# A change to a kernel

A Trainium2 kernel in Tile. Each change is traced through the code before it is run; then its result is given, and at the end why.

## The inputs

From the reference program:

~~~python
D_MODEL = 1024
BATCH = 1
SEQ = 1024
DEPTH = 1
CHUNK = 64
HEAD_SIZE = 64
D_RWKV = D_MODEL
N_RWKV_HEADS = D_RWKV // HEAD_SIZE
D_CONV = D_MODEL
CONV_WIDTH = 31
D_DECAY_LORA = 64
D_AAA_LORA = 64
D_GATE_LORA = 128
D_FF = 4 * D_MODEL
N_BRANCHES = 2
RMS_EPS = 1e-6
LN_EPS = 1e-5
GN_EPS = 64e-5
DECAY_OFFSET = 0.5
COL_RKV = 3 * D_RWKV
COL_GLU = 2 * D_CONV
COL_GATE = N_BRANCHES * D_MODEL
IN_COLS = COL_RKV + COL_GLU + COL_GATE
kernel_name = "hybrid_rwkv7_conformer_gated_block"
_drawn_inputs = setup_inputs
def setup_inputs(seed: int = 0) -> dict:
    key = jax.random.key(seed)
    ks = iter(jax.random.split(key, 40))
    L = DEPTH
    f32 = jnp.float32
    def nrm(shape, scale):
        return jax.random.normal(next(ks), shape, f32) * scale
    def unif(shape, lo, hi):
        return jax.random.uniform(next(ks), shape, f32, minval=lo, maxval=hi)
    return {
        "x": nrm((BATCH, SEQ, D_MODEL), 1.0),
        "norm_mix_g": 1.0 + nrm((L, D_MODEL), 0.05),
        "w_in": nrm((L, D_MODEL, IN_COLS), D_MODEL ** -0.5),
        "b_gate": nrm((L, COL_GATE), 0.1),
        "mu_rkv": unif((L, COL_RKV), 0.0, 1.0),
        "mu_lora": unif((L, 3, D_MODEL), 0.0, 1.0),
        "decay_w0": unif((L, D_RWKV), -3.0, 2.0),
        "decay_w1": nrm((L, D_MODEL, D_DECAY_LORA), D_MODEL ** -0.5),
        "decay_w2": nrm((L, D_DECAY_LORA, D_RWKV), 0.1),
        "aaa_a0": nrm((L, D_RWKV), 0.1),
        "aaa_a1": nrm((L, D_MODEL, D_AAA_LORA), D_MODEL ** -0.5),
        "aaa_a2": nrm((L, D_AAA_LORA, D_RWKV), 0.5 * D_AAA_LORA ** -0.5),
        "gate_g1": nrm((L, D_MODEL, D_GATE_LORA), D_MODEL ** -0.5),
        "gate_g2": nrm((L, D_GATE_LORA, D_RWKV), D_GATE_LORA ** -0.5),
        "k_k": 0.85 + nrm((L, D_RWKV), 0.05),
        "k_a": 1.0 + nrm((L, D_RWKV), 0.05),
        "r_k": nrm((L, N_RWKV_HEADS, HEAD_SIZE), 0.1),
        "ln_x_g": 1.0 + nrm((L, D_RWKV), 0.05),
        "ln_x_b": nrm((L, D_RWKV), 0.02),
        "w_rwkv_proj": nrm((L, D_RWKV, D_MODEL), D_RWKV ** -0.5),
        "conv_w": nrm((L, CONV_WIDTH, D_CONV), CONV_WIDTH ** -0.5),
        "conv_b": nrm((L, D_CONV), 0.02),
        "conv_ln_g": 1.0 + nrm((L, D_CONV), 0.05),
        "conv_ln_b": nrm((L, D_CONV), 0.02),
        "w_conv_proj": nrm((L, D_CONV, D_MODEL), D_CONV ** -0.5),
        "w_out": nrm((L, D_MODEL, D_MODEL), D_MODEL ** -0.5),
        "norm_ff_g": 1.0 + nrm((L, D_MODEL), 0.05),
        "w_ff1": nrm((L, D_MODEL, D_FF), D_MODEL ** -0.5),
        "w_ff2": nrm((L, D_FF, D_MODEL), 0.5 * D_FF ** -0.5),
        "norm_final_g": 1.0 + nrm((D_MODEL,), 0.05),
    }
def setup_inputs(seed=0):
    import zlib
    import numpy as np
    out = dict(_drawn_inputs(seed))
    spreads = {}
    factors = {'b_gate': 3.61,
     'aaa_a0': 4.065,
     'k_k': 46.693,
     'k_a': 3.643,
     'ln_x_g': 4.235,
     'ln_x_b': 8.0,
     'conv_b': 4.549,
     'conv_ln_g': 3.055,
     'conv_ln_b': 8.0,
     'norm_ff_g': 3.24}
    for name, (base, spread) in spreads.items():
        noise = np.random.default_rng([zlib.crc32(name.encode()), seed]).standard_normal(out[name].shape)
        drawn = base * np.exp(spread * noise) if base else spread * noise
        out[name] = __import__('jax').numpy.asarray(drawn.astype(out[name].dtype))
    for name, factor in factors.items():
        out[name] = (out[name] * factor).astype(out[name].dtype)
    return out
~~~

## The kernel

This version passes the check below. Parts that the changes do not touch are left out, as marked.

~~~python
import math
from contextlib import ExitStack
import numpy as np
import concourse.bass as bass
import concourse.tile as tile
from concourse import mybir
from concourse._compat import with_exitstack
F32 = mybir.dt.float32
F32R = mybir.dt.float32r
AF = mybir.ActivationFunctionType
ALU = mybir.AluOpType
PSUM = bass.MemoryType.PSUM
DRAM = bass.MemoryType.DRAM
P = 128
T = 1024
NK = 8
SEG = 512
NSEG = 2
NCH = 8
CW = 31
TICK = 1850.0
GAP = 2000.0
DSHARE = 0.95
NT = 24
W_LB = 2
W_XZ = 2
N_SUB = 2
TRACE = True
KAPPA = math.exp(-0.5)
LN2 = math.log(2.0)
RMS_EPS = 1e-6
LN_EPS = 1e-5
GN_EPS = 64e-5
VEC_NAMES = [
# ... lines 35 to 37 left out
VOFF = {n: 8 * i for i, n in enumerate(VEC_NAMES)}
NVEC = 8 * len(VEC_NAMES)
C_GM = 0
C_SM = C_GM + 128
C_M16 = C_SM + SEG
C_ID = C_M16 + 64
C_ON = C_ID + 128
NCONST = C_ON + 128
C_BO = NCONST
def make_consts():
    c = np.zeros((P, NCONST + 128), np.float32)
    r = np.arange(P)[:, None]
    s = r % 64
    t = np.arange(64)[None, :]
    c[:, C_GM : C_GM + 64] = s < t
    c[:, C_GM + 64 : C_GM + 128] = s <= t
    c[:, C_SM : C_SM + SEG] = (np.arange(SEG) % 64 != 0)[None, :]
    c[:, C_M16 : C_M16 + 64] = (s // 32 == t // 32) & (t // 16 == s // 16 + 1)
    j = np.arange(P)[None, :]
    c[:, C_ID : C_ID + P] = r == j
    c[:, C_BO : C_BO + P] = r // 64 == j // 64
# ... lines 59 to 61 left out
def tile_hybrid_block(ctx: ExitStack, tc: tile.TileContext, xT, win, wap, wcp, wop, wf1, wf2,
                      vec, convw, wa1, g1, w2a2, g2, consts, eye16, out, dbg=None):
    nc = tc.nc
    sync = nc.sync
    class Ordered:
        def __init__(self, engine, price, on):
            self.engine = engine
            self.price = price
            self.on = on
            self.last = None
            self.work = 0.0
        def __getattr__(self, name):
            f = getattr(self.engine, name)
            def issue(*a, **k):
                ins = f(*a, **k)
                self.work += self.price(*a, **k)
                if self.on:
                    if self.last is not None:
                        tc.add_manual_dep(ins.ins, self.last.name, mybir.DependencyInfo(
                            mybir.DependencyClass.NoSync, mybir.DependencyReason.DATA), reason="order")
                    self.last = ins.ins
                else:
                    self.last = None
                return ins
            return issue
    def width(ap):
        return math.prod(ap.shape[1:])
    def mm_price(o, l, r, **k):
        n = width(r) / 2.4
        if r.dtype == F32:
            n *= 2 if l.shape[0] <= 64 and width(l) <= 64 else 4
        return n
    def ew_price(*a, **k):
        return 60 + width(k["out"] if "out" in k else a[0]) / 0.96
    pe = Ordered(nc.tensor, mm_price, True)
    dve = Ordered(nc.vector, ew_price, False)
    act = Ordered(nc.scalar, ew_price, False)
    pool = Ordered(nc.gpsimd, ew_price, False)
    cp = ctx.enter_context(tc.tile_pool(name="cp", bufs=1))
    big = ctx.enter_context(tc.tile_pool(name="big", bufs=2))
    wp = ctx.enter_context(tc.tile_pool(name="wp", bufs=2))
    gp = ctx.enter_context(tc.tile_pool(name="gp", bufs=3, space=PSUM))
    lp = ctx.enter_context(tc.tile_pool(name="lp", bufs=1, space=PSUM))
    mp = ctx.enter_context(tc.tile_pool(name="mp", bufs=2, space=PSUM))
    chp = ctx.enter_context(tc.tile_pool(name="chp", bufs=1, space=PSUM))
    op = ctx.enter_context(tc.tile_pool(name="op", bufs=1, space=PSUM))
    dr = ctx.enter_context(tc.tile_pool(name="dr", bufs=1, space=DRAM))
    def dtile(name, shape):
        return dr.tile(shape, F32, tag=name, name=name)
# ... lines 111 to 116 left out
    al_d = [dtile(f"al_d{i}", [P, T]) for i in range(NK)]
    bn_d = [dtile(f"bn_d{i}", [P, T]) for i in range(NK)]
    tg_d = dtile("tg_d", [P, T])
    NSCR = 2
# ... lines 121 to 123 left out
    cst = cp.tile([P, NCONST], F32, tag="cst", name="cst")
    vt = cp.tile([P, NVEC], F32, tag="vt", name="vt")
    cw = cp.tile([P, NK, CW], F32, tag="cw", name="cw")
    nps = ExitStack()
    np_ = nps.enter_context(tc.tile_pool(name="np", bufs=1))
    xt = np_.tile([P, NK, T], F32, tag="xt", name="xt")
    for kt in range(NK):
        sync.dma_start(xt[:, kt, 0:SEG], xT[kt * P : (kt + 1) * P, 0:SEG])
    sync.dma_start(cst, consts[:, 0:NCONST])
    bones = np_.tile([P, P], F32, tag="bones", name="bones")
    sync.dma_start(bones, consts[:, C_BO : C_BO + P])
    sync.dma_start(vt, vec)
    for kt in range(NK):
# ... lines 137 to 143 left out
    bias = cp.tile([P, 2], F32, tag="bias", name="bias")
    pool.memset(bias[:, 0:1], GN_EPS)
    pool.memset(bias[:, 1:2], math.log(256.0))
    bonr = cp.tile([P, P], F32R, tag="bonr", name="bonr")
    act.activation(bonr, bones, AF.Copy)
    def v(n, i):
        return vt[:, VOFF[n] + i : VOFF[n] + i + 1]
    drv = {}
    def derive(name, src, n, s1, s2):
        t = cp.tile([P, n], F32, tag=name, name=name)
        dve.tensor_scalar(out=t, in0=vt[:, VOFF[src] : VOFF[src] + n], scalar1=s1, scalar2=s2,
                          op0=ALU.mult, op1=ALU.add)
        drv[name] = t
# ... lines 157 to 164 left out
    derive("hclb", "clb", 8, 0.5, 0.0)
    dve.tensor_scalar(out=cw, in0=cw, scalar1=0.5, scalar2=None, op0=ALU.mult)
    derive("ncb", "cb", 8, -1.0, 0.0)
    cws = cp.tile([P, NK, 16], F32, tag="cws", name="cws")
# ... lines 169 to 171 left out
    def dv(n, i):
        return drv[n][:, i : i + 1]
    def gev(name):
        return wp.tile([P, SEG], F32, tag="gev", name=name)
    nload = [0]
    def load_weight(src):
        raw = wp.tile([P, 4, P], F32, tag="raw", name="raw")
        sync.dma_start(raw, src)
        def halve():
            hi = wp.tile([P, 4, P], F32R, tag="whi", name="whi")
            lo = wp.tile([P, 4, P], F32R, tag="wlo", name="wlo")
            act.activation(hi, raw, AF.Copy)
            eng = pool if nload[0] % 2 else dve
            nload[0] += 1
            eng.tensor_tensor(out=lo, in0=raw, in1=hi.bitcast(F32), op=ALU.subtract)
            return hi, lo
        return halve
    def split(hi, lo, src, eng=None):
        act.activation(hi, src, AF.Copy)
        (eng or dve).tensor_tensor(out=lo, in0=src, in1=hi.bitcast(F32), op=ALU.subtract)
    WAIT = "wait"
    def stream(pick):
        after = []
        def halves():
            while True:
                u = pick()
                if u is None:
                    return
                if u is WAIT:
                    yield WAIT, None, None
                elif callable(u):
                    yield u, None, None
                else:
                    for kh in range(2):
                        yield u, kh, load_weight(u[0][:, 4 * kh : 4 * kh + 4, :])
        def follow():
            todo = after[:]
            after.clear()
            for f in todo:
                g = f()
                if g is not None:
                    after.append(g)
        ahead = halves()
        q = []
        def fetch():
            while len(q) < 2 and not (q and q[-1][0] is WAIT):
                e = next(ahead, None)
                if e is None:
                    return
                q.append(list(e) + [None])
        def halve_next():
            if q and q[0][1] is not None and q[0][3] is None:
                q[0][3] = q[0][2]()
        fetch()
        while True:
# ... lines 227 to 244 left out
            if kh == 0:
                ps = {s: gp.tile([P, SEG], F32, tag="g", name="g") for s in segs}
# ... lines 247 to 263 left out
    def run(units):
        todo = list(units)
        for _ in stream(lambda: todo.pop(0) if todo else None):
            pass
    def gemm(wsrc, rhs, evac, segs=(0, 1)):
        run([(wsrc, rhs, evac, segs)])
    def wview(w, m):
        return w[m].rearrange("p (k c) -> p k c", c=P)
    def rms_scale(acc, eps):
        ps = lp.tile([P, SEG], F32, tag="l", name="l")
        pe.matmul(ps, ones, acc, start=True, stop=True)
        rs = acc
        dve.tensor_scalar(out=rs, in0=ps, scalar1=eps, scalar2=None, op0=ALU.add)
        act.activation(rs, rs, AF.Ln)
        act.activation(rs, rs, AF.Exp, scale=-0.5)
        return rs
    TP = T + 2
    hhi = big.tile([P, NK, TP], F32R, tag="big", name="hhi")
    hlo = big.tile([P, NK, TP], F32R, tag="big", name="hlo")
    with nps:
        zc = np_.tile([P, NK, 2], F32, tag="zc", name="zc")
        zd = np_.tile([P, 520], F32, tag="zd", name="zd")
# ... lines 286 to 289 left out
        for s in range(NSEG):
            sl = slice(s * SEG, (s + 1) * SEG)
            acc = np_.tile([P, SEG], F32, tag="acc", name="acc", bufs=2)
            for kt in range(NK):
                sq = np_.tile([P, SEG], F32, tag="sq", name="sq", bufs=3)
# ... lines 295 to 300 left out
            for kt in range(NK):
                h = np_.tile([P, SEG], F32, tag="h", name="h", bufs=3)
# ... lines 303 to 308 left out
    def hrhs(kt, s):
        a = 1 + s * SEG
        return hhi[:, kt, a : a + SEG], hlo[:, kt, a : a + SEG]
    H0, H1 = slice(0, 64), slice(64, 128)
    with ExitStack() as st:
        sp = st.enter_context(tc.tile_pool(name="sp", bufs=1))
        tp = st.enter_context(tc.tile_pool(name="tp", bufs=5))
        rp = st.enter_context(tc.tile_pool(name="rp", bufs=3))
        qp = st.enter_context(tc.tile_pool(name="qp", bufs=4))
        def t2k(name):
            return tp.tile([P, SEG], F32, tag="t2k", name=name)
        def lps():
            return lp.tile([P, SEG], F32, tag="l", name="l")
        def ch(ap):
            return ap.rearrange("p (c t) -> p c t", t=64)
        def lora1(wsrc, mus, ncols, evac):
            ps = [gp.tile([P, SEG], F32, tag="g", name="g") for _ in range(NSEG)]
            for kh in range(2):
                raw = wp.tile([P, 4, P], F32, tag="raw", name="raw")
                sync.dma_start(raw, wsrc[:, 4 * kh : 4 * kh + 4, :])
                for cur in (True, False):
# ... lines 330 to 337 left out
                    whi = wp.tile([P, 4, P], F32R, tag="whi", name="whi")
                    wlo = wp.tile([P, 4, P], F32R, tag="wlo", name="wlo")
# ... lines 340 to 353 left out
        def zt(tag, name, dt=F32R):
            return [qp.tile([P, SEG], dt, tag=tag, name=f"{name}{i}") for i in range(NSEG)]
        def decay_and_a():
# ... lines 357 to 359 left out
            for tgt, src, hi, lo in ((sw, w2a2[0:64], H0, H1), (sa, w2a2[64:128], H1, H0)):
                for i in range(NSEG):
                    cs = slice(i * SEG, (i + 1) * SEG)
                    raw = qp.tile([P, SEG], F32, tag="pl", name="zraw")
                    sync.dma_start(raw[H0], src[:, cs])
                    sync.dma_start(raw[H1], src[:, cs])
                    full = qp.tile([P, SEG], F32R, tag="mr", name="zfull")
# ... lines 367 to 369 left out
            def ev(s, ps):
                act.activation(xw[s][H0], ps[H0], AF.Tanh)
                act.activation(xw[s][H1], ps[H1], AF.Copy)
                for r1, own, other in ((r1w, H0, H1), (r1a, H1, H0)):
                    act.activation(r1[s][own], xw[s][own], AF.Copy)
                    act.activation(r1[s][other], xw[s][own], AF.Copy)
                    dve.tensor_tensor(out=r2[s][own], in0=xw[s][own], in1=r1[s].bitcast(F32)[own],
                                      op=ALU.subtract)
            yield from lora1(wa1, [(0, 0), (1, 64)], 64, ev)
            ZA.append((sw, sa, r1w, r1a, r2))
        ZA = []
        def second_layer(_):
            sw, sa, r1w, r1a, r2 = ZA[0]
            for p in range(NK):
                i, cs = p // 4, slice((p % 4) * P, (p % 4 + 1) * P)
                for s in range(NSEG):
                    sl = slice(s * SEG, (s + 1) * SEG)
                    pss = []
                    for wt_, r1, own in ((sw, r1w, H0), (sa, r1a, H1)):
                        ps = mp.tile([P, SEG], F32, tag="m", name="za")
                        pe.matmul(ps, wt_[i][:, cs], r1[s], start=True, stop=False)
                        pe.matmul(ps, wt_[i][own, cs], r2[s][own], start=False, stop=True)
                        pss.append(ps)
                    yield
                    for ps, nm, dst in zip(pss, ("hw0", "ha0"), (z_d, al_d)):
                        t = qp.tile([P, SEG], F32, tag="pr", name="za")
                        act.activation(t, ps, AF.Tanh, bias=dv(nm, p), scale=0.5)
                        if dst is z_d:
                            dve.tensor_scalar(out=t, in0=t, scalar1=0.5, scalar2=0.5, op0=ALU.mult, op1=ALU.add)
                        sync.dma_start(dst[p][:, sl], t)
        def gate_lora():
            def ev(s, ps):
                t = gev("xg")
                act.activation(t, ps, AF.Tanh, scale=0.5)
                dve.tensor_scalar(out=t, in0=t, scalar1=0.5, scalar2=0.5, op0=ALU.mult, op1=ALU.add)
                sync.dma_start(tg_d[:, s * SEG : (s + 1) * SEG], t)
            yield from lora1(g1, [(2, 0)], 128, ev)
        RKV = {}
        def u_rkv(p, which):
            base = "rkv".index(which)
            last = sp.tile([P, 1], F32, tag="last", name="last", bufs=2)
            def evac(s, ps):
                sh = sp.tile([P, SEG + 1], F32, tag="sh", name="sh")
                if s == 0:
                    dve.memset(sh[:, 0:1], 0.0)
                else:
                    dve.tensor_copy(sh[:, 0:1], last)
                act.activation(sh[:, 1 : SEG + 1], ps, AF.Copy, scale=v("mur", 8 * base + p))
                def rest():
                    t = rp.tile([P, SEG], F32, tag=which, name=which)
                    dve.scalar_tensor_tensor(out=t, in0=ps, scalar=dv("omu", 8 * base + p),
                                             in1=sh[:, 0:SEG], op0=ALU.mult, op1=ALU.add)
                    if s == 0:
                        dve.tensor_copy(last, sh[:, SEG : SEG + 1])
                    RKV[which, NSEG * p + s] = t
                return lambda: rest
            return (wview(win, 8 * base + p), hrhs, evac, (0, 1))
        D = {}
        def parts(src):
            hi = sp.tile([P, SEG], F32R, tag="hsh", name="hsh")
            act.activation(hi, src, AF.Copy)
            lo = sp.tile([P, SEG], F32R, tag="hsl", name="hsl")
            return src, hi, lo
        def parts_lo(src, hi, lo):
            pool.tensor_tensor(out=lo, in0=src, in1=hi.bitcast(F32), op=ALU.subtract)
        def headsum(src, hi, lo):
            ps = lps()
            pe.matmul(ps, bonr, hi, start=True, stop=False)
            pe.matmul(ps, bonr, lo, start=False, stop=True)
            return ps
        def prep(i):
            p, s = divmod(i, NSEG)
            sl = slice(s * SEG, (s + 1) * SEG)
            need("k", i)
            E = D[i] = {"q": [{}, {}]}
# ... lines 445 to 447 left out
            sync.dma_start(ta, al_d[p][:, sl])
            sq = t2k("sq")
            act.activation(sq, k, AF.Square, scale=v("kk", p))
            yield
            hs = parts(sq)
            wt = sp.tile([P, NCH, 65], F32, tag="wt", name="wt")
            pool.memset(wt[:, :, 0:1], 1.0)
            yield
            parts_lo(*hs)
# ... lines 457 to 465 left out
            yield
            rn = sq
            dve.tensor_scalar(out=rn, in0=ps, scalar1=1e-24, scalar2=65536.0, op0=ALU.max, op1=ALU.mult)
            wc = E["wc"] = sp.tile([P, NCH, 1], F32, tag="wc", name="wc", bufs=3)
            pool.tensor_copy(wc, wt[:, :, 64:65])
            yield
            act.activation(rn, rn, AF.Ln)
# ... lines 473 to 482 left out
            bk = E["bk"] = sp.tile([P, NCH, 2, 64], F32, tag="bk", name="bk")
# ... lines 484 to 488 left out
            dve.tensor_tensor(out=k2, in0=k, in1=ta, op=ALU.mult)
            done.add(("k", i))
            rkk = t2k("rkk")
            dve.scalar_tensor_tensor(out=rkk, in0=r, scalar=v("rk", p), in1=k2, op0=ALU.mult, op1=ALU.mult)
# ... lines 493 to 495 left out
            def probe(q):
                qs = slice(4 * q, 4 * q + 4)
                pr = E["q"][q]["pr"] = qp.tile([P, 4, 2, 64], F32, tag="pr", name="pr")
                dve.tensor_tensor(out=pr[:, :, 0, :], in0=ch(kk)[:, qs, :], in1=wt[:, qs, 0:64], op=ALU.mult)
                dve.tensor_tensor(out=pr[:, :, 1, :], in0=ch(r)[:, qs, :], in1=wt[:, qs, 1:65], op=ALU.mult)
# ... lines 501 to 508 left out
            need("v", i)
            bn = rkk
            dve.tensor_tensor(out=bn, in0=ps, in1=RKV["v", i], op=ALU.mult)
            yield
            sync.dma_start(bn_d[p][:, sl], bn)
        def v_tm(i):
            vv = RKV["v", i]
            pv = mp.tile([P, 4, P], F32, tag="m", name="pv")
            for w in range(4):
                pe.transpose(pv[:, w, :], vv[:, w * P : (w + 1) * P], ident)
            done.add(("v", i))
            yield
            for q in range(2):
                sav = qp.tile([P, 4, P], F32, tag="sav", name="sav")
                stv = qp.tile([P, 2, 4, 64], F32, tag="stv", name="stv")
# ... lines 524 to 530 left out
                D[i]["q"][q].update(sav=sav, stv=stv)
                if i % NSEG == 0 and q == 0:
                    pool.memset(stv[0:64, 0, 0, :], 0.0)
                    pool.memset(stv[64:128, 1, 0, :], 0.0)
                yield
        def front(i, q):
            E = D[i]
            bk, Q = E["bk"], E["q"][q]
            if q == 1:
                E["probe"](1)
                done.add(("r", i))
            pt = mp.tile([P, 4, P], F32, tag="m", name="pt")
            for j in range(4):
# ... lines 544 to 546 left out
            bkt = Q["bkt"] = qp.tile([P, 4, P], F32, tag="bkt", name="bkt")
            act.activation(bkt, pt, AF.Copy)
            pl = Q["pl"] = qp.tile([P, 2, 4, 64], F32, tag="pl", name="pl")
            act.activation(pl[0:64, 0], pr[0:64, :, 0, :], AF.Copy)
            act.activation(pl[64:128, 1], pr[64:128, :, 0, :], AF.Copy)
            if q == 0:
                E["lt"] = sp.tile([P, NCH, 64], F32, tag="lt", name="lt")
            lt = E["lt"]
            if q == 1:
                yield
            mr = Q["mr"] = qp.tile([P, 2, 4, 64], F32, tag="mr", name="mr")
            qs = slice(4 * q, 4 * q + 4)
            def mk(a, rows):
                return gm[rows, a : a + 1, :].to_broadcast([rows.stop - rows.start, 4, 64])
            for h in range(2):
                rows = slice(64 * h, 64 * h + 64)
                pg = mp.tile([P, 4, P], F32, tag="m", name="pg")
# ... lines 564 to 566 left out
                yield
                act.activation(lt[rows, qs, :], pg[H0, :, 0:64], AF.Copy)
                dst = pl[H1, 0] if h == 0 else pl[H0, 1]
                dve.tensor_tensor(out=dst, in0=pg[H1, :, 0:64], in1=mk(0, H1), op=ALU.mult)
                dve.tensor_tensor(out=mr[:, h], in0=pg[:, :, 64:128], in1=mk(1, slice(0, 128)), op=ALU.mult)
        def front0(i):
            yield from front(i, 0)
        def front1(i):
            yield from front(i, 1)
        def invert(i):
            E = D[i]
            lt = E["lt"]
            sl_, sx, sz = scr_l[i % NSCR], scr_x[i % NSCR], scr_z[i % NSCR]
            def mat(d, h):
                return d.rearrange("(c h r) -> h c r", h=2, r=4160)[h][:, 0:4096].rearrange(
                    "c (s t) -> s c t", t=64)
            def blk(d):
                return d.rearrange("(q r) -> q r", r=1040)[:, 0:1024].rearrange(
                    "q (s t) -> q s t", t=64)[:, :, 0:16]
            xb = sp.tile([64, 16, 16], F32, tag="xb", name="xb")
            sync.dma_start(xb, eye16)
            for h in range(2):
                sync.dma_start(mat(sl_, h), lt[64 * h : 64 * h + 64])
            lm = sp.tile([P, NCH, 64], F32, tag="lm", name="lm")
            yield
            dve.tensor_tensor(out=lm, in0=lt, in1=m16.unsqueeze(1).to_broadcast([P, NCH, 64]), op=ALU.mult)
            lb = sp.tile([64, 16, 16], F32, tag="lb", name="lb")
            sync.dma_start(lb, blk(sl_))
            for _ in range(W_LB):
                yield
            tmp = sp.tile([64, 16, 16], F32, tag="tmpb", name="tmpb")
            for j in range(15):
                nr, ncol = 15 - j, j + 1
                lcol = lb[:, j, j + 1 : 16].unsqueeze(2).to_broadcast([64, nr, ncol])
                xrow = xb[:, j : j + 1, 0:ncol].to_broadcast([64, nr, ncol])
                pool.tensor_tensor(out=tmp[:, 0:nr, 0:ncol], in0=lcol, in1=xrow, op=ALU.mult)
                pool.tensor_tensor(out=xb[:, j + 1 : 16, 0:ncol], in0=xb[:, j + 1 : 16, 0:ncol],
                                   in1=tmp[:, 0:nr, 0:ncol], op=ALU.add)
                if j % N_SUB == N_SUB - 1:
                    yield
            zb = lb
            pool.tensor_copy(zb, xb.rearrange("q a b -> q b a"))
            sync.dma_start(blk(sx), xb)
            yield
            sync.dma_start(blk(sz), zb)
            xz = sp.tile([P, 2, NCH, 64], F32, tag="xz", name="xz")
# ... lines 613 to 624 left out
            px = mp.tile([P, NCH, 32], F32, tag="m", name="px")
            for c in range(NCH):
                for r in TOPS:
                    pe.matmul(px[r, c, :], z0[r, c, 0:32], t1[r, c, 0:32], start=True, stop=True)
# ... lines 629 to 632 left out
            z2 = E["z"] = sp.tile([P, NCH, 64], F32, tag="z2", name="z2", bufs=2)
            dve.tensor_tensor(out=z2, in0=z0, in1=pz, op=ALU.add)
            yield
            pt = mp.tile([P, NCH, 32], F32, tag="m", name="pt2")
            for c in range(NCH):
                for r, b in zip(TOPS, BOTS):
                    pe.matmul(pt[b, c, :], lt[r, c, 32:64], x0[r, c, 0:32], start=True, stop=True)
            t2 = t1[:, :, 0:32]
            for b in BOTS:
                act.activation(t2[b], pt[b], AF.Copy)
            yield
            pz2 = mp.tile([P, NCH, 32], F32, tag="m", name="pz2")
            for c in range(NCH):
                for r, b in zip(TOPS, BOTS):
                    pe.matmul(pz2[r, c, :], t2[b, c, :], z2[b, c, 32:64], start=True, stop=True)
            for r in TOPS:
                act.activation(z2[r, :, 32:64], pz2[r], AF.Copy)
        TOPS = [slice(64 * h, 64 * h + 32) for h in range(2)]
        BOTS = [slice(64 * h + 32, 64 * h + 64) for h in range(2)]
        def mm64(lhs, rhs):
            ps = mp.tile([P, NCH, 64], F32, tag="m", name="pi")
            for c in range(NCH):
                for h in range(2):
                    rows = slice(64 * h, 64 * h + 64)
                    pe.matmul(ps[rows, c, :], lhs[rows, c, :], rhs[rows, c, :], start=True, stop=True)
            return ps
        def chain(i):
            p, s = divmod(i, NSEG)
            E = D[i]
            z, wc = E["z"], E["wc"]
            hr = [H0, H1]
            po = op.tile([P, NCH, 64], F32, tag="o", name="po")
            for c in range(NCH):
                q, j = divmod(c, 4)
                Q = E["q"][q]
                pc = chp.tile([P, 3, 64], F32, tag="c", name="pc")
                ps1, ps2, ps3 = pc[:, 0], pc[:, 1], pc[:, 2]
                for h in range(2):
                    pe.matmul(ps1[hr[h]], Q["pl"][:, h, j, :], Q["stv"][:, h, j, :], start=True, stop=True)
                rs = sp.tile([P, 64], F32, tag="rsb", name="rsb", bufs=2)
                act.activation(rs, ps1, AF.Copy)
                for h in range(2):
                    pe.matmul(po[hr[h], c, :], Q["stv"][hr[h], h, j, :], Q["pr"][hr[h], j, 1, :],
                              start=True, stop=False)
                last = s == NSEG - 1 and c == NCH - 1
                if not last:
                    stw = sp.tile([P, 64], F32, tag="stw", name="stw", bufs=2)
                    for h in range(2):
                        act.activation(stw[hr[h]], Q["stv"][hr[h], h, j, :], AF.Copy,
                                       scale=wc[hr[h], c, 0:1])
                yield
                for h in range(2):
                    pe.matmul(ps2[hr[h]], z[hr[h], c, :], rs[hr[h]], start=True, stop=True)
                dve.tensor_copy(Q["sav"][0:64, j, 0:64], ps2[0:64])
                act.activation(Q["sav"][0:64, j, 64:128], ps2[64:128], AF.Copy)
                yield
                if not last:
                    for h in range(2):
                        pe.matmul(ps3[hr[h]], Q["bkt"][:, j, 64 * h : 64 * h + 64],
                                  Q["sav"][:, j, 64 * h : 64 * h + 64], start=True, stop=True)
                    if c < NCH - 1:
                        nq, nj = divmod(c + 1, 4)
                        nstv = E["q"][nq]["stv"]
                    else:
                        nj, nstv = 0, D[i + 1]["q"][0]["stv"]
                    for h in range(2):
                        dve.scalar_tensor_tensor(out=nstv[hr[h], h, nj, :], in0=ps3[hr[h]],
                                                 scalar=wc[hr[h], c, 0:1], in1=stw[hr[h]],
                                                 op0=ALU.mult, op1=ALU.add)
                for h in range(2):
                    pe.matmul(po[hr[h], c, :], Q["sav"][:, j, 64 * h : 64 * h + 64], Q["mr"][:, h, j, :],
                              start=False, stop=True)
                if c == NCH - 1:
                    o = E["o"] = sp.tile([P, SEG], F32, tag="gno", name="o")
                    act.activation(o, po.rearrange("p c t -> p (c t)"), AF.Copy)
                yield
        def group_norm(i):
            p, s = divmod(i, NSEG)
            sl = slice(s * SEG, (s + 1) * SEG)
            o = D[i]["o"]
            bn = sp.tile([P, SEG], F32, tag="gnb", name="gnb")
            sync.dma_start(bn, bn_d[p][:, sl])
            hs = parts(o)
            yield
            parts_lo(*hs)
            yield
            ps = headsum(*hs)
            yield
            dve.scalar_tensor_tensor(out=o, in0=ps, scalar=-1.0 / 64, in1=o, op0=ALU.mult, op1=ALU.add)
            yield
            sq = sp.tile([P, SEG], F32, tag="gns", name="gsq")
            act.activation(sq, o, AF.Square)
            yield
            hs = parts(sq)
            yield
            parts_lo(*hs)
            yield
            ps = headsum(*hs)
            yield
            act.activation(sq, ps, AF.Ln, scale=1.0 / 64, bias=bias[:, 0:1])
            yield
            act.activation(sq, sq, AF.Exp, scale=-0.5)
            yield
            dve.tensor_tensor(out=o, in0=o, in1=sq, op=ALU.mult)
            dve.scalar_tensor_tensor(out=o, in0=o, scalar=v("lxg", p), in1=bn, op0=ALU.mult, op1=ALU.add)
            yield
            sync.dma_start(a_d[p][:, sl], o)
        convs = []
        def glu_units(p):
            U = {}
            def ev_b(s, ps):
                U[s] = gev("thb")
                act.activation(U[s], ps, AF.Tanh, scale=0.5)
            def ev_a(s, ps):
                if s == 0:
                    while convs:
                        conv_ops(1, dve.work + TICK)
                    U["u"] = sp.tile([P, 2, 16 + SEG], F32, tag="u", name="u")
                    pool.memset(U["u"][:, :, 0:16], 0.0)
                a = 16 + s * SEG // 2
                dve.scalar_tensor_tensor(
                    out=U["u"][:, :, a : a + SEG // 2].rearrange("p a n -> p n a"),
                    in0=U[s].rearrange("p (n a) -> p n a", a=2), scalar=1.0,
                    in1=ps.rearrange("p (n a) -> p n a", a=2), op0=ALU.add, op1=ALU.mult)
                if s == NSEG - 1:
                    convs.append(conv(p, U["u"]))
            return [(wview(win, 32 + p), hrhs, ev_b, (0, 1)), (wview(win, 24 + p), hrhs, ev_a, (0, 1))]
        def conv(p, u):
            x0, x1 = u[:, 0], u[:, 1]
            def tap(x, a, start=0):
                return x[:, 16 - a : 16 - a + SEG]
            fa = sp.tile([P, SEG], F32, tag="fa", name="fa")
            fb = sp.tile([P, 1 + SEG], F32, tag="fb", name="fb")
            xs = sp.tile([P, 16 + SEG], F32, tag="xs", name="xs")
            pool.memset(fb[:, 0:1], 0.0)
            act.activation(fa, tap(x0, 0), AF.Copy, scale=cw[:, p, 30:31])
            act.activation(fb[:, 1:], tap(x1, 0), AF.Copy, scale=cw[:, p, 29:30])
            yield
            dve.tensor_tensor(out=xs, in0=x0, in1=x1, op=ALU.add)
            yield
            for a in range(1, 16):
                for f, x, w in ((fa, x0, 30 - 2 * a), (fb[:, 1:], x1, 29 - 2 * a)):
                    if w >= 0:
                        dve.scalar_tensor_tensor(out=f, in0=tap(x, a), scalar=cw[:, p, w : w + 1], in1=f,
                                                 op0=ALU.mult, op1=ALU.add)
                        yield
            y = u.rearrange("p a n -> p (a n)")[:, 0:T]
            ye = y.rearrange("p (n a) -> p a n", a=2)
            dve.scalar_tensor_tensor(out=ye[:, 0], in0=fa, scalar=v("cb", p), in1=fb[:, 0:SEG],
                                     op0=ALU.add, op1=ALU.add)
            yield
            dve.scalar_tensor_tensor(out=fa, in0=fa, scalar=dv("ncb", p), in1=fb[:, 1:],
                                     op0=ALU.add, op1=ALU.add)
            yield
            done.add(("conv", p))
            for a in range(16):
                dve.scalar_tensor_tensor(out=ye[:, 1] if a == 15 else fa, in0=tap(xs, a),
                                         scalar=cws[:, p, 15 - a : 16 - a], in1=fa,
                                         op0=ALU.mult, op1=ALU.subtract if a == 0 else ALU.add)
                yield
            sync.dma_start(c_d[p], y)
        def gate_unit(n):
            m, gi = n % NK, n // NK
            gd = (ga_d, gc_d)[gi]
            def evac(s, ps):
                t = gev("gt")
                act.activation(t, ps, AF.Tanh, scale=0.5, bias=dv("hbg", 8 * gi + m))
                sync.dma_start(gd[m][:, s * SEG : (s + 1) * SEG], t)
            return (wview(win, 40 + n), hrhs, evac, (0, 1))
        done = set()
        def passed(*names):
            return lambda: all(i < 0 or (n, i) in done for n, i in names)
        todo = [(passed(), [u_rkv(0, "k"), decay_and_a, u_rkv(0, "r"), u_rkv(0, "v"), gate_lora])]
        for p in range(NK):
            if p:
                i = NSEG * p + NSEG - 1 - 3
                todo += [(passed((n, i)), [u_rkv(p, n)]) for n in "krv"]
        todo += [(lambda p=p: p == 0 or ("conv", p - 1) in done, glu_units(p)) for p in range(NK)]
        todo += [(passed(), [gate_unit(n)]) for n in range(2 * NK)]
        now = []
        def pick():
            if not now:
                n = next((j for j, (ready, _) in enumerate(todo) if ready()), None)
                if n is None:
                    return WAIT if todo else None
                now.extend(todo.pop(n)[1])
            return now.pop(0)
        G = stream(pick)
        def large(until):
            while pe.work < until:
                e = next(G, None)
                if not e:
                    return e is not None
            return True
        def need(which, i):
            while (which, i) not in RKV:
                if TRACE: print("need", which, i)
                if not next(G):
                    raise RuntimeError((which, i))
        def conv_ops(n, until):
            while convs and n > 0 and dve.work < until:
                n -= 1
                if next(convs[0], "end") == "end":
                    convs.pop(0)
        NI = NK * NSEG
        PLAN = [(7, 2, prep), (20, 2, front0), (24, 2, front1), (29, 2, v_tm), (28, 2, invert), (29, 0, group_norm)]
        PLAN = [(t % NT, d - t // NT, f) for t, d, f in PLAN]
        while not ZA:
            next(G)
        for e in (dve, act, pool):
            e.on = True
        pe0 = pe.work
        behind = 0
        n = 0
        for i in range(-2, NI + 1):
            if i == -2:
                live = [second_layer(0)]
            for t in range(NT):
                if i == NI and t > 18:
                    continue
                n += 1
                d0 = dve.work
                if t == 0 and 0 <= i < NI:
                    live.insert(0, chain(i))
                live = [g for g in live if next(g, "end") != "end"]
                for t0, d, f in PLAN:
                    if t0 == t and 0 <= i + d < NI:
                        g = f(i + d)
                        next(g)
                        live.append(g)
                if TRACE and pe.work > pe0 + n * TICK: print("tick over", i, t, pe.work - pe0 - n * TICK)
                large(pe0 + n * TICK)
                if i == NI:
                    behind = 0
                conv_ops(2, d0 + TICK * DSHARE - behind)
                behind = max(0, behind + dve.work - d0 - TICK)
            if TRACE: print("step", i, len(todo), len(convs), pe.work-pe0-n*TICK)
        while convs or any(len(u) == 2 for _, u in todo):
            large(pe.work + TICK)
            conv_ops(2, dve.work + TICK)
        for e in (dve, act, pool):
            e.on = False
    lt_ = ctx.enter_context(tc.tile_pool(name="late", bufs=1))
    wk = ctx.enter_context(tc.tile_pool(name="wk", bufs=4))
    def wkt(name):
        return wk.tile([P, SEG], F32, tag="wk", name=name)
    def acts(name):
        return [(lt_.tile([P, T], F32R, tag="act", name=f"{name}h{i}", bufs=16),
                 lt_.tile([P, T], F32R, tag="act", name=f"{name}l{i}", bufs=16)) for i in range(NK)]
    def arhs(tiles):
        def f(kt, s):
            h, l = tiles[kt]
            return h[:, s * SEG : (s + 1) * SEG], l[:, s * SEG : (s + 1) * SEG]
        return f
    tas = ExitStack()
    ta_ = tas.enter_context(tc.tile_pool(name="ta", bufs=1))
    g2t = ta_.tile([P, T], F32, tag="g2t", name="g2t")
    sync.dma_start(g2t, g2)
    tg = ta_.tile([P, T], F32, tag="tg", name="tg")
    sync.dma_start(tg, tg_d)
    A = acts("a")
    for s in range(NSEG):
        for kt in range(NK):
            sl = slice(s * SEG, (s + 1) * SEG)
            large(pe.work + GAP)
            y3 = wkt("y3")
            sync.dma_start(y3, a_d[kt][:, sl])
            ps = lp.tile([P, SEG], F32, tag="l", name="l")
            pe.matmul(ps, g2t[:, kt * P : (kt + 1) * P], tg[:, sl], start=True, stop=True)
            dve.scalar_tensor_tensor(out=y3, in0=y3, scalar=v("lxb", kt), in1=ps, op0=ALU.add, op1=ALU.mult)
            split(A[kt][0][:, sl], A[kt][1][:, sl], y3)
    while large(pe.work + 1):
        pass
    mean = [None, None]
    for s in range(NSEG):
        sl = slice(s * SEG, (s + 1) * SEG)
        acc = lt_.tile([P, SEG], F32, tag="cmean", name="cmean", bufs=2)
        for kt in range(NK):
            c = wkt("cl")
            if kt == 0:
                sync.dma_start(acc, c_d[kt][:, sl])
            else:
                sync.dma_start(c, c_d[kt][:, sl])
                dve.tensor_tensor(out=acc, in0=acc, in1=c, op=ALU.add)
        ps = lp.tile([P, SEG], F32, tag="l", name="l")
        pe.matmul(ps, ones, acc, start=True, stop=True)
        act.activation(acc, ps, AF.Copy)
        mean[s] = acc
    crs = [None, None]
    for s in range(NSEG):
        sl = slice(s * SEG, (s + 1) * SEG)
        acc = lt_.tile([P, SEG], F32, tag="cvar", name="cvar", bufs=2)
        for kt in range(NK):
            c = wkt("cl")
            sync.dma_start(c, c_d[kt][:, sl])
            dve.tensor_tensor(out=c, in0=c, in1=mean[s], op=ALU.subtract)
            if kt == 0:
                act.activation(acc, c, AF.Square)
            else:
                act.activation(c, c, AF.Square)
                dve.tensor_tensor(out=acc, in0=acc, in1=c, op=ALU.add)
        crs[s] = rms_scale(acc, LN_EPS)
    chi = big.tile([P, NK, TP], F32R, tag="big", name="chi")
    clo = big.tile([P, NK, TP], F32R, tag="big", name="clo")
    def ev_pa(m):
        def f(s, ps):
            sl = slice(s * SEG, (s + 1) * SEG)
            g = wkt("ga")
            sync.dma_start(g, ga_d[m][:, sl])
            dve.scalar_tensor_tensor(out=g, in0=g, scalar=1.0, in1=ps, op0=ALU.add, op1=ALU.mult)
            sync.dma_start(y_d[m][:, sl], g)
        return f
    def conv_act(kt, s):
        sl = slice(s * SEG, (s + 1) * SEG)
        c = wkt("cn")
        sync.dma_start(c, c_d[kt][:, sl])
        dve.tensor_tensor(out=c, in0=c, in1=mean[s], op=ALU.subtract)
        dve.tensor_tensor(out=c, in0=c, in1=crs[s], op=ALU.mult)
        th = wkt("cth")
        act.activation(th, c, AF.Tanh, scale=dv("hclg", kt), bias=dv("hclb", kt))
        act.activation(c, c, AF.Identity, scale=v("clg", kt), bias=v("clb", kt))
        dve.scalar_tensor_tensor(out=c, in0=th, scalar=1.0, in1=c, op0=ALU.add, op1=ALU.mult)
        split(chi[:, kt, sl], clo[:, kt, sl], c, pool)
    for m in range(NK):
        gemm(wview(wap, m), arhs(A), ev_pa(m))
        conv_act(m, 0)
        conv_act(m, 1)
    Y = acts("y")
    def ev_pc(m):
        def f(s, ps):
            sl = slice(s * SEG, (s + 1) * SEG)
            g = wkt("gc")
            sync.dma_start(g, gc_d[m][:, sl])
            ya = wkt("ya")
            sync.dma_start(ya, y_d[m][:, sl])
            dve.scalar_tensor_tensor(out=g, in0=g, scalar=1.0, in1=ps, op0=ALU.add, op1=ALU.mult)
            dve.scalar_tensor_tensor(out=g, in0=g, scalar=0.5, in1=ya, op0=ALU.mult, op1=ALU.add)
            split(Y[m][0][:, sl], Y[m][1][:, sl], g)
        return f
    def crhs(kt, s):
        return chi[:, kt, s * SEG : (s + 1) * SEG], clo[:, kt, s * SEG : (s + 1) * SEG]
# ... lines 974 to 976 left out
    xp = ctx.enter_context(tc.tile_pool(name="xp", bufs=1))
    x1 = [xp.tile([P, T], F32, tag=f"x1_{m}", name=f"x1_{m}") for m in range(NK)]
    nacc = [lt_.tile([P, SEG], F32, tag="cvar", name=f"nacc{s}", bufs=2) for s in range(NSEG)]
    def add_square(s, m, acc, src):
        if m == 0:
            act.activation(acc, src, AF.Square)
        else:
            t = wkt("sq")
            act.activation(t, src, AF.Square)
            dve.tensor_tensor(out=acc, in0=acc, in1=t, op=ALU.add)
    def ev_x1(m):
        def f(s, ps):
            sl = slice(s * SEG, (s + 1) * SEG)
            t = wkt("xr")
            sync.dma_start(t, xT[m * P : (m + 1) * P, sl])
            dve.scalar_tensor_tensor(out=x1[m][:, sl], in0=ps, scalar=0.5, in1=t, op0=ALU.mult, op1=ALU.add)
            add_square(s, m, nacc[s], x1[m][:, sl])
        return f
    h2h = big.tile([P, NK, TP], F32R, tag="big", name="h2h")
    h2l = big.tile([P, NK, TP], F32R, tag="big", name="h2l")
    for s in range(NSEG):
        for m in range(NK):
            gemm(wview(wop, m), arhs(Y), ev_x1(m), segs=(s,))
        rs = rms_scale(nacc[s], RMS_EPS)
        sl = slice(s * SEG, (s + 1) * SEG)
        for kt in range(NK):
            t = wkt("h2")
            dve.scalar_tensor_tensor(out=t, in0=x1[kt][:, sl], scalar=v("nff", kt), in1=rs,
                                     op0=ALU.mult, op1=ALU.mult)
            split(h2h[:, kt, sl], h2l[:, kt, sl], t, dve if kt % 2 else pool)
    def h2rhs(kt, s):
        return h2h[:, kt, s * SEG : (s + 1) * SEG], h2l[:, kt, s * SEG : (s + 1) * SEG]
    NG = 4
    for g in range(NG):
        Fh = acts(f"f{g}_")
        def ev_f(i):
            def f(s, ps):
                sl = slice(s * SEG, (s + 1) * SEG)
                t = wkt("fr")
                act.activation(t, ps, AF.Relu)
                act.activation(t, t, AF.Square)
                split(Fh[i][0][:, sl], Fh[i][1][:, sl], t)
            return f
        for i in range(NK):
            gemm(wview(wf1, 8 * g + i), h2rhs, ev_f(i))
        lastg = g == NG - 1
        fa = [lt_.tile([P, SEG], F32, tag="cmean", name=f"fa{s}", bufs=2) for s in range(NSEG)] if lastg else None
        def ev_2(m):
            def f(s, ps):
                sl = slice(s * SEG, (s + 1) * SEG)
                dve.tensor_tensor(out=x1[m][:, sl], in0=x1[m][:, sl], in1=ps, op=ALU.add)
                if lastg:
                    add_square(s, m, fa[s], x1[m][:, sl])
            return f
        if not lastg:
            for m in range(NK):
                gemm(wview(wf2, 8 * g + m), arhs(Fh), ev_2(m))
        else:
            for s in range(NSEG):
                for m in range(NK):
                    gemm(wview(wf2, 8 * g + m), arhs(Fh), ev_2(m), segs=(s,))
                rs = rms_scale(fa[s], RMS_EPS)
                sl = slice(s * SEG, (s + 1) * SEG)
                for m in range(NK):
                    t = wkt("ot")
                    dve.scalar_tensor_tensor(out=t, in0=x1[m][:, sl], scalar=v("nfin", m), in1=rs,
                                             op0=ALU.mult, op1=ALU.mult)
# ... lines 1044 to 1049 left out
    def wl(w):
        k, m = w.shape
        return c(w.reshape(k // 1024, 8, P, m // P, P).transpose(0, 3, 2, 1, 4)).reshape(-1, P, 1024)
    def cols(a):
        return np.asarray(a).reshape(-1, P).T
    def kw(w):
        return w.reshape(8, P, w.shape[1]).transpose(1, 0, 2)
    def a(z):
        return np.asarray(z)
# ... lines 1059 to 1074 left out
def kernel(**inputs):
    import concourse.bacc as bacc
    from concourse.bass_utils import run_bass_kernel_spmd
    arrays = host_arrays(**inputs)
    nc = bacc.Bacc("TRN2", target_bir_lowering=False, num_devices=1)
    args = [nc.dram_tensor(n, z.shape, mybir.dt.from_np(z.dtype), kind="ExternalInput").ap()
            for n, z in arrays.items()]
    args.append(nc.dram_tensor("outT", (1024, 1024), F32, kind="ExternalOutput").ap())
    with tile.TileContext(nc) as tc:
        tile_hybrid_block(tc, *args)
    r = run_bass_kernel_spmd(nc, [arrays], core_ids=[0])
    return np.ascontiguousarray(r.results[0]["outT"].T).reshape(1, 1024, 1024)
~~~

## The check

Each version is built for the chip and then run in the instruction-level simulator with its race detector on. The run must end, and the outputs must be finite and agree with the reference within bounds. A version can fail by a data race, a semaphore race, a deadlock, NaN or inf, wrong values, a read of memory that it has not written, or a refusal by the build. The simulator fills memory that was never written with NaN and refuses most reads of bytes that still belong to an earlier tile. Tile gives a tile its slot at its first write; tiles of one tag take their slots in the order in which the code first writes them, while other ready work may be reordered; a deadlock over slots is found when the kernel is built.

## Change 1, to the kernel above

~~~diff
--- before.py
+++ after.py
@@ -732,8 +732,10 @@
             act.activation(sq, ps, AF.Ln, scale=1.0 / 64, bias=bias[:, 0:1])
             yield
             act.activation(sq, sq, AF.Exp, scale=-0.5)
-            yield
+            for _ in range(6):
+                yield
             dve.tensor_tensor(out=o, in0=o, in1=sq, op=ALU.mult)
+            yield
             dve.scalar_tensor_tensor(out=o, in0=o, scalar=v("lxg", p), in1=bn, op0=ALU.mult, op1=ALU.add)
             yield
             sync.dma_start(a_d[p][:, sl], o)
@@ -771,6 +773,8 @@
             dve.tensor_tensor(out=xs, in0=x0, in1=x1, op=ALU.add)
             yield
             for a in range(1, 16):
+                if a == 8:
+                    done.add(("conv", p))
                 for f, x, w in ((fa, x0, 30 - 2 * a), (fb[:, 1:], x1, 29 - 2 * a)):
                     if w >= 0:
                         dve.scalar_tensor_tensor(out=f, in0=tap(x, a), scalar=cw[:, p, w : w + 1], in1=f,
@@ -784,7 +788,6 @@
             dve.scalar_tensor_tensor(out=fa, in0=fa, scalar=dv("ncb", p), in1=fb[:, 1:],
                                      op0=ALU.add, op1=ALU.add)
             yield
-            done.add(("conv", p))
             for a in range(16):
                 dve.scalar_tensor_tensor(out=ye[:, 1] if a == 15 else fa, in0=tap(xs, a),
                                          scalar=cws[:, p, 15 - a : 16 - a], in1=fa,
@@ -835,8 +838,8 @@
                 if next(convs[0], "end") == "end":
                     convs.pop(0)
         NI = NK * NSEG
-        PLAN = [(7, 2, prep), (20, 2, front0), (24, 2, front1), (29, 2, v_tm), (28, 2, invert), (29, 0, group_norm)]
-        PLAN = [(t % NT, d - t // NT, f) for t, d, f in PLAN]
+        PLAN = [(2, 2, prep), (24, 0, group_norm), (15, 2, front0), (24, 2, front1), (34, 2, v_tm), (28, 2, invert)]
+        PLAN = [(t % NT, d - t // NT, n, f) for n, (t, d, f) in enumerate(PLAN)]
         while not ZA:
             next(G)
         for e in (dve, act, pool):
@@ -846,20 +849,17 @@
         n = 0
         for i in range(-2, NI + 1):
             if i == -2:
-                live = [second_layer(0)]
+                live = [(len(PLAN), second_layer(0))]
             for t in range(NT):
-                if i == NI and t > 18:
+                if i == NI and t > 20:
                     continue
                 n += 1
                 d0 = dve.work
                 if t == 0 and 0 <= i < NI:
-                    live.insert(0, chain(i))
-                live = [g for g in live if next(g, "end") != "end"]
-                for t0, d, f in PLAN:
-                    if t0 == t and 0 <= i + d < NI:
-                        g = f(i + d)
-                        next(g)
-                        live.append(g)
+                    live.append((-1, chain(i)))
+                live += [(rank, f(i + d)) for t0, d, rank, f in PLAN if t0 == t and 0 <= i + d < NI]
+                live.sort(key=lambda g: g[0])
+                live = [g for g in live if next(g[1], "end") != "end"]
                 if TRACE and pe.work > pe0 + n * TICK: print("tick over", i, t, pe.work - pe0 - n * TICK)
                 large(pe0 + n * TICK)
                 if i == NI:
@@ -891,8 +891,8 @@
     tg = ta_.tile([P, T], F32, tag="tg", name="tg")
     sync.dma_start(tg, tg_d)
     A = acts("a")
-    for s in range(NSEG):
-        for kt in range(NK):
+    for kt in range(NK):
+        for s in range(NSEG):
             sl = slice(s * SEG, (s + 1) * SEG)
             large(pe.work + GAP)
             y3 = wkt("y3")
@@ -900,26 +900,28 @@
             ps = lp.tile([P, SEG], F32, tag="l", name="l")
             pe.matmul(ps, g2t[:, kt * P : (kt + 1) * P], tg[:, sl], start=True, stop=True)
             dve.scalar_tensor_tensor(out=y3, in0=y3, scalar=v("lxb", kt), in1=ps, op0=ALU.add, op1=ALU.mult)
-            split(A[kt][0][:, sl], A[kt][1][:, sl], y3)
+            split(A[kt][0][:, sl], A[kt][1][:, sl], y3, pool if kt % 2 else dve)
     while large(pe.work + 1):
         pass
     mean = [None, None]
-    for s in range(NSEG):
+    crs = [None, None]
+    def conv_mean(s):
         sl = slice(s * SEG, (s + 1) * SEG)
         acc = lt_.tile([P, SEG], F32, tag="cmean", name="cmean", bufs=2)
         for kt in range(NK):
-            c = wkt("cl")
             if kt == 0:
                 sync.dma_start(acc, c_d[kt][:, sl])
             else:
+                c = wkt("cl")
                 sync.dma_start(c, c_d[kt][:, sl])
                 dve.tensor_tensor(out=acc, in0=acc, in1=c, op=ALU.add)
+        yield
         ps = lp.tile([P, SEG], F32, tag="l", name="l")
         pe.matmul(ps, ones, acc, start=True, stop=True)
         act.activation(acc, ps, AF.Copy)
         mean[s] = acc
-    crs = [None, None]
-    for s in range(NSEG):
+        yield
+    def conv_var(s):
         sl = slice(s * SEG, (s + 1) * SEG)
         acc = lt_.tile([P, SEG], F32, tag="cvar", name="cvar", bufs=2)
         for kt in range(NK):
@@ -931,7 +933,9 @@
             else:
                 act.activation(c, c, AF.Square)
                 dve.tensor_tensor(out=acc, in0=acc, in1=c, op=ALU.add)
+        yield
         crs[s] = rms_scale(acc, LN_EPS)
+        yield
     chi = big.tile([P, NK, TP], F32R, tag="big", name="chi")
     clo = big.tile([P, NK, TP], F32R, tag="big", name="clo")
     def ev_pa(m):
@@ -953,10 +957,21 @@
         act.activation(c, c, AF.Identity, scale=v("clg", kt), bias=v("clb", kt))
         dve.scalar_tensor_tensor(out=c, in0=th, scalar=1.0, in1=c, op0=ALU.add, op1=ALU.mult)
         split(chi[:, kt, sl], clo[:, kt, sl], c, pool)
+    def conv_branch():
+        for f in (conv_mean, conv_var):
+            for _ in zip(f(0), f(1)):
+                yield
+        for kt in range(NK):
+            for s in range(NSEG):
+                conv_act(kt, s)
+            if kt % 2:
+                yield
+    background = conv_branch()
     for m in range(NK):
+        next(background, None)
         gemm(wview(wap, m), arhs(A), ev_pa(m))
-        conv_act(m, 0)
-        conv_act(m, 1)
+    for _ in background:
+        pass
     Y = acts("y")
     def ev_pc(m):
         def f(s, ps):
~~~

### Trace

1. The diff, hunk by hunk.
   - `group_norm`: six yields instead of one after the `Exp`, and one yield between the two DVE ops. Tags `gno`, `gnb`, `gns`.
   - `conv`: `done.add(("conv", p))` moves from after the `ncb` op to `a == 8`.
   - `PLAN`: prep 7→2, group_norm 29→24, front0 20→15, front1 24 and invert 28 unchanged, v_tm 29→34, plus a rank field.
   - Step loop: generators are sorted by rank, with the chain at -1; the last step runs to tick 20.
   - A-building loop: kt becomes the outer loop, and the low half goes to Pool for odd kt. Tags `act`, `wk`, `l`.
   - `conv_mean` and `conv_var` become generators; in `conv_mean`, `wkt("cl")` is allocated only for kt > 0. Tags `cmean`, `cvar`, `wk`, `l`.
   - `conv_branch` interleaves these and `conv_act` with the eight `wap` gemms; it writes `chi` and `clo`.

2. Group norm timing. PLAN gives (0, -1), so step i tick 0 starts `group_norm(i-1)`. The chain has three yields per c: c=0 takes ticks 0-2, c=3 ticks 9-11, c=7 ticks 21-23. `E["o"]` is written at tick 23, before the next step's tick 0. Group norm then has parts at 0, parts_lo 1, headsum 2, subtract 3, square 4, parts 5, parts_lo 6, headsum 7, Ln 8, Exp 9, multiply 15, scale 16 and DMA 17. `gno` (one slot) is next written at tick 23, so it is free. In the last step ticks 0..20 run and 17 is inside. Closed.

3. `hsh`, `hsl` and `l` have one slot each and are shared by `prep` and `group_norm`. Prep starts at tick 2, and parts at 3 follows the group norm headsum at 2. The offset between the two is unchanged (5 and 7 before, 0 and 2 now). The order inside a tick is reversed, prep now being first. Prep's second `parts` lies in lines left out, so a same-tick collision cannot be decided there.

4. Conv marker. Moving it earlier lets `glu_units(p+1)` start sooner. `ev_a` at s == 0 still runs `while convs: conv_ops(...)` before it allocates the single-slot `u`, so every remaining tap of the older conv is emitted first. That line closes it.

5. RKV slots. `u_rkv(p, "v")` needs `("v", 2p-2)`, added by `v_tm(2p-2)` at step 2p-3 tick 10. `prep(2p)` asks for v at step 2p-2, later. For r, `front1(2p-2)` runs at step 2p-3 tick 0. For k, `prep(2p-2)` is in step 2p-4. `stv` of i+1 is made at ticks 11-12 and the chain needs it at tick 23. Closed.

6. `qp` tags with four slots. `front0(i+2)`, started at tick 15 of step i, takes the `pl` and `bkt` slots of (i, 0). Chain c=3 reads `pl` at tick 9 and `bkt` at tick 11, both before 15. `mr` of (i, 0) is last read at tick 11. Closed. For `pr`, the reader is at tick 9 and the emission tick of `probe(0)` is in lines left out.

7. `lt`: `E["lt"] = sp.tile([P, NCH, 64], F32, tag="lt", name="lt")`, and `sp` has `bufs=1`. One slot serves all i. Step i runs `invert(i+1)` from tick 4 and `front0(i+2)` from tick 15. Question: has invert(i+1) read `lt` for the last time before front0(i+2) writes the next one?

8. Invert by hand. Tick 4: DMAs of `lt` out, yield. Tick 5: `lm`, `lb`, yield; `W_LB = 2` adds the yield of tick 6. Tick 7: j=0,1. Tick 8: j=2,3. Middle, tick 10: j=6,7. Tick 13: j=12,13. Tick 14: j=14, `zb`, DMA to `sx`, yield. Tick 15: DMA to `sz`, `xz` allocated. Then come lines left out, then `px`, `z2`, and one printed yield before `pe.matmul(pt[b, c, :], lt[r, c, 32:64], ...)`. Even with no hidden yield this read is emitted at tick 16 at the earliest. `W_XZ = 2` suggests 18 or later.

9. Front0 by hand. Tick 15: `pt` transposes, yield (in the gap 544-546); tick 16: `bkt`, `pl`, `mr`, then `pg` for h=0, yield. Tick 17: `act.activation(lt[rows, qs, :], pg[H0, :, 0:64], AF.Copy)`, the first write of the new `lt`, then `pg` for h=1. Only three-line gaps are hidden there (544-546 and 564-566). With front0 at rank 2 and invert at rank 5, front0 is also emitted first within a tick. So, with that read at 18 or later, the new `lt` is written in code order before the old `lt` is last read. Before the change, front0's write was at tick 22, with invert ahead of it in `live`.

10. Does the wait close into a cycle? The `lt` copy of front0(i+2) needs the sole slot, freed only after the `pt2` matmuls of invert(i+1). Those write a tile of tag `m` (`mp`, `bufs=2`). Tiles of one tag are first written in code order: `pg` h=0 and `pg` h=1 come ahead of `pt2`. With two slots, `pt2` needs `pg` h=0 released, and that tile is read by the blocked `lt` copy. So the copy waits for `pt2`, `pt2` waits for `pg`, and `pg` waits for the copy.

11. A second closure is the ACT order. `act.on = True` chains ACT instructions in code order. Invert's later ACT copies (`t2[b]`, `z2[r, :, 32:64]`) stand behind the blocked copy, and `pz2`, after `pt2` on the PE, needs `t2`. Reordering other work cannot help, since the slots alone close the cycle.

12. First occurrence: step i=-2 has only front0(0), whose `lt` is fresh. Step i=-1 runs invert(0) from tick 4 and front0(1) from tick 15, so the cycle appears at tick 17 of step -1. It repeats through step 13, where front0(15) meets invert(14).

13. Tail. `zip(f(0), f(1))` gives both halves two yields, and mean and crs for s=1 are assigned before the second. m=0,1 run the means, m=2,3 the variances, m=4..7 two kt each, and `for _ in background` drains the rest. `mean[s]` exists before `conv_var` reads it. `chi` is first written after `while large(...)` has emptied the stream that reads `hhi`. The Pool split has SBUF operands only, in line with the Trainium skill's PSUM page, which bars GpSimd from PSUM. All waits point to earlier code. Closed.

14. Weighing. The tail, group norm and RKV moves close; steps 3 and 6 leave two items that hidden lines decide. The `lt` slot is the first and strongest fault, resting on printed lines apart from the small gaps in `front` and the use of `W_XZ` in `invert`. The schedule moved front0 five ticks earlier while invert stayed at 28 and `lt` stayed single-buffered. The forecast is a slot deadlock found when the kernel is built.

Verdict before the run: it deadlocks (chance of passing: 7 in 100).

### Result

The version deadlocked.

~~~text
DeadlockException: Deadlock detected!
Tile lt_1485 (needed by I-1498, InstActivation from kernel.py::76) is waiting for a slot of tag 'lt' (without tag= or offset=, a tile's tag is its name) of pool 'sp' (bufs=1); all of that tag's slots are held by lt_1028.
Tile pi_1516 (needed by I-1517, InstMatmult from kernel.py::76) is waiting for a slot of tag 'm' of pool 'mp' (bufs=2); all of that tag's slots are held by pg_1487, pg_1501.
Tile raw_1652 (needed by I-1653, InstDMACopy from kernel.py::179) is waiting for a slot of tag 'raw' (without tag= or offset=, a tile's tag is its name) of pool 'wp' (bufs=2); all of that tag's slots are held by raw_1446, raw_1559.
Tile xb_2408 (needed by I-2409, InstDMACopy from kernel.py::587) is waiting for a slot of tag 'xb' (without tag= or offset=, a tile's tag is its name) of pool 'sp' (bufs=1); all of that tag's slots are held by xb_1768.
Tile gnb_2966 (needed by I-2967, InstDMACopy from kernel.py::714) is waiting for a slot of tag 'gnb' (without tag= or offset=, a tile's tag is its name) of pool 'sp' (bufs=1); all of that tag's slots are held by gnb_2294.
If the tiles on a line above must be live at the same time, raise bufs= for their tag or give some of them another tag.
  line 1098, in kernel: with tile.TileContext(nc) as tc:
~~~

## Trying a fix

Trace step 10 found this: `lt_1485` is the next `lt`, whose copy I-1498 waits for `lt_1028`; `pg_1487` and `pg_1501` hold both `m` slots, blocking `pi_1516`, an invert matmul tile even earlier than `pt2`. The `front0` entry must start late enough for `invert` to finish reading.

~~~diff
--- before.py
+++ after.py
@@ -839,5 +839,5 @@
                     convs.pop(0)
         NI = NK * NSEG
-        PLAN = [(2, 2, prep), (24, 0, group_norm), (15, 2, front0), (24, 2, front1), (34, 2, v_tm), (28, 2, invert)]
+        PLAN = [(2, 2, prep), (24, 0, group_norm), (21, 2, front0), (24, 2, front1), (34, 2, v_tm), (28, 2, invert)]
         PLAN = [(t % NT, d - t // NT, n, f) for n, (t, d, f) in enumerate(PLAN)]
         while not ZA:
~~~

The new `lt` is written at tick 23. In the passing kernel it was written at 22, with `invert` ahead in that tick, so its last read is likely at 22 or before; the new ranks reverse that order, hence 21 as start, not 20. `front0` ends in the tick in which `front1` starts, ahead of it by rank, and no space is added. Left-out lines could still hide a `pr`, `hsh` or `l` slot fault from the earlier `prep`. Chance of passing: 76 in 100.

The patched version passed the check.

The run confirms that a `front0` start at 21 closes the `lt` deadlock and that no second fault stops this build or run; the patched version was not run on a chip. It does not show the tick of `invert`'s last read, which depends on left-out lines; the try inferred from the passing kernel that it was likely 22 or before. The patch cures the fault for the check. It gives up the change's earlier `front0` start, one tick later than before the change. A second `lt` slot is another place, 2 KiB per partition more; the pools already take nearly all of the about 208 KiB, so another tag would first have to give up room.

## Why change 1 failed

A tag with one slot needs the old tile's last read emitted before the new tile's first write, unless that read can go ahead without the blocked write. The rule comes from Tile's slot order and `bufs=1` of `sp`. Before the change the first new `lt` write came at tick 22, with `invert` ahead of `front0` in `live`, and the kernel passed with that order.

On a chip. The build stops while the instructions are being ordered, so no program exists and nothing reaches a chip.

The trace in hindsight. Steps 7 to 10 decided it, and they hold on the point that matters: one `lt` slot, the new write at tick 17, the old read behind it, and two `m` slots filled by `pg`. Step 10 closes the cycle through `pt2`; the message shows an earlier invert tile as the one that waits, and its call stands in left-out lines. The first result settles that no hidden line frees `lt` in time. Step 11 does not show the ACT order to be a second closure by the copies it names: `t2[b]` and `z2[r, :, 32:64]`, and `pz2`, all come after the `pt2` matmuls, which are the last readers of the old `lt`, so the blocked copy does not wait for them. Steps 3 and 6 left prep's second `parts` and the tick of `probe(0)` to left-out lines. The patched version keeps `prep` at 2 and `group_norm` at 24 and passes, so neither item brought a fault there.

To carry over. When a start tick in a software pipeline moves earlier, recount for each tag, starting with those of one slot, whether the first write of the tile that reuses a slot is still emitted after the last read of the tile that held it. If it is not, check whether that read depends on the blocked write, for example through a slot of another tag held by a tile which the blocked write must read, or through work that an engine's forced order puts behind the blocked write. When the order within a tick changes too, count that tick again.
